# A change to a kernel

A Trainium2 kernel in Tile. Each change is traced through the code before it is run; then its result is given, and at the end why.

## The inputs

From the reference program:

~~~python
D_MODEL = 1024
BATCH = 1
SEQ = 1024
DEPTH = 1
GRID_W = 64
CTX_LEN = 256
NA_HEADS = 8
NA_DH = 64
NA_W = NA_HEADS * NA_DH
NA_KH = 8
NA_KW = 16
GDN_HEADS = 4
GDN_DK = 128
GDN_DV = 128
GDN_W = GDN_HEADS * GDN_DV
GDN_QKV_W = 2 * GDN_HEADS * GDN_DK + GDN_W
GDN_CHUNK = 64
CONV_K = 5
ROPE_AXIS_DIM = GDN_DK // 2
ROPE_BASE = 10000.0
EPS = 1e-6
MIX_W = NA_W + GDN_W
IN_WIDTHS = (NA_W, NA_W, NA_W, NA_W, GDN_QKV_W, GDN_W, 2 * GDN_HEADS, 2 * GDN_HEADS)
IN_DIM = sum(IN_WIDTHS)
IN_SPLITS = tuple(int(s) for s in np.cumsum(IN_WIDTHS)[:-1])
kernel_name = 'hybrid_natten_gdn_diffusion_block'
_drawn_inputs = setup_inputs
def setup_inputs(seed: int = 0) -> dict:
    key = jax.random.key(seed)
    ks = jax.random.split(key, 16)
    f32 = jnp.float32
    nrm = lambda kk, shape, s: jax.random.normal(kk, shape, f32) * s
    x = nrm(ks[0], (BATCH, SEQ, D_MODEL), 1.0)
    c = nrm(ks[1], (BATCH, D_MODEL), 1.0)
    ctx = nrm(ks[2], (BATCH, CTX_LEN, D_MODEL), 1.0)
    c_ctx = nrm(ks[3], (D_MODEL,), 1.0)
    w_ada = nrm(ks[4], (DEPTH, D_MODEL, 3 * D_MODEL), 0.5 * D_MODEL ** -0.5)
    b_ada = nrm(ks[5], (DEPTH, 3 * D_MODEL), 0.01)
    g_pre = 1.0 + nrm(ks[6], (DEPTH, D_MODEL), 0.02)
    g_post = 1.0 + nrm(ks[7], (DEPTH, D_MODEL), 0.02)
    w_in = nrm(ks[8], (DEPTH, D_MODEL, IN_DIM), D_MODEL ** -0.5)
    conv_w = nrm(ks[9], (DEPTH, CONV_K, GDN_QKV_W), CONV_K ** -0.5)
    rpb = nrm(ks[10], (DEPTH, NA_HEADS, 2 * NA_KH - 1, 2 * NA_KW - 1), 0.1)
    A_log = jnp.log(jax.random.uniform(ks[11], (DEPTH, 2, GDN_HEADS), f32, 1.0, 16.0))
    dt = jnp.exp(jax.random.uniform(ks[12], (DEPTH, 2, GDN_HEADS), f32,
                                    math.log(1e-3), math.log(1e-1)))
    dt_bias = dt + jnp.log(-jnp.expm1(-dt))
    gdn_norm_w = 1.0 + nrm(ks[13], (DEPTH, GDN_DV), 0.02)
    w_out = nrm(ks[14], (DEPTH, MIX_W, D_MODEL), MIX_W ** -0.5)
    return {'x': x, 'c': c, 'ctx': ctx, 'c_ctx': c_ctx, 'w_ada': w_ada, 'b_ada': b_ada,
            'g_pre': g_pre, 'g_post': g_post, 'w_in': w_in, 'conv_w': conv_w, 'rpb': rpb,
            'A_log': A_log, 'dt_bias': dt_bias, 'gdn_norm_w': gdn_norm_w, 'w_out': w_out}
def setup_inputs(seed=0):
    import zlib
    import numpy as np
    out = dict(_drawn_inputs(seed))
    spreads = {}
    factors = {'b_ada': 4.821, 'g_pre': 6.551, 'g_post': 8.0, 'rpb': 8.0, 'gdn_norm_w': 8.0}
    for name, (base, spread) in spreads.items():
        noise = np.random.default_rng([zlib.crc32(name.encode()), seed]).standard_normal(out[name].shape)
        drawn = base * np.exp(spread * noise) if base else spread * noise
        out[name] = jnp.asarray(drawn.astype(out[name].dtype))
    for name, factor in factors.items():
        out[name] = (out[name] * factor).astype(out[name].dtype)
    return out
~~~

## The kernel

This version passes the check below. Parts that the changes do not touch are left out, as marked.

~~~python
import math
from contextlib import ExitStack
import ml_dtypes
import numpy as np
import concourse.bass as bass
import concourse.tile as tile
from concourse import mybir
from concourse._compat import with_exitstack
F32 = mybir.dt.float32
F32R = mybir.dt.float32r
I32 = mybir.dt.int32
AF = mybir.ActivationFunctionType
ALU = mybir.AluOpType
AX = mybir.AxisListType
PSUM = bass.MemoryType.PSUM
DRAM = bass.MemoryType.DRAM
P = 128
D = 1024
S = 1024
CT = 256
KC = 8
EPS = 1e-6
NEG = -1.0e30
NCOLS = (24, 32, 32, 24)
KCOL0 = (0, 8, 24, 40)
GCOL0 = (8, 0, 0, 0)
CTYPE = (0, 1, 1, 2)
GW = 497
RPB_FRONT = 136
RPB_LEN = 136 + 3720 + 136
SKEW = RPB_LEN + 240
# ... lines 32 to 70 left out
MOFF = {}
# ... lines 72 to 76 left out
MTOT = _o
W_PARTS = ([((1288, 248), (4096, 16)), ((0, P), (512, P)), ((1024, 264),)]
           + [((c, P),) for c in [1536] + [P * j + o for j in range(1, 4) for o in (0, 512, 1536)]
              + [2048 + P * j for j in range(12)] + [3584 + P * j for j in range(4)]])
W_OFF = {}
# ... lines 82 to 85 left out
def by_partition(w):
    return w.reshape(KC, P, -1).transpose(1, 0, 2)
def layout_inputs(inp):
# ... lines 89 to 110 left out
    return {k: np.ascontiguousarray(v) for k, v in arrays.items()}
def bc(ap, shape):
    return ap.to_broadcast(shape)
W_ORDER = [0, 3, 1, 2, 4, 5, 6, 7]
class K:
    def __init__(self, tc, I, out, dbg=None):
        self.tc, self.nc, self.I, self.out = tc, tc.nc, I, out
        self.dbg = dbg or {}
        self.na_first = None
        self.gm = {}
        self.gate = self.after = None
    def order(self, r, before):
        self.tc.add_manual_dep(r.ins, before, mybir.DependencyInfo(mybir.DependencyClass.NoSync,
                               mybir.DependencyReason.DATA), reason="order on a queue")
    def load(self, dst, src, gate=None):
        r = self.nc.sync.dma_start(dst, src)
        self.last_load = r.ins.name
        gate = gate or self.gate
        if gate:
            self.order(r, gate)
    def dump(self, name, ap):
        if name in self.dbg:
            self.nc.sync.dma_start(self.dbg[name], ap)
    def rsqrt(self, pool, x, n, tag, eps):
        y = pool.tile([P, n], F32, name=f"rq_y_{tag}", tag=f"rq_y{n}")
        self.nc.gpsimd.tensor_scalar(y, x, eps, None, ALU.add)
        self.nc.gpsimd.tensor_tensor(y, y, bc(self.mhalf, [P, n]), ALU.pow)
        return y
    def setup(self, ctx):
        tc, nc, I = self.tc, self.nc, self.I
        self.cp = ctx.enter_context(tc.tile_pool(name="cp", bufs=1, side="left"))
        self.dp = ctx.enter_context(tc.tile_pool(name="dp", bufs=1, space=DRAM))
        cp = self.cp
        c128 = cp.tile([P, 3 * P + 2], F32, name="c128")
# ... lines 145 to 149 left out
        self.cols = cp.tile([P, 117], F32, name="cols")
        self.gg_dram = self.dp.tile([1, D], F32, name="gg_dram")
        self.nwh = cp.tile([P, 1], F32, name="nwh")
        self.ones = cp.tile([P, 1], F32, name="ones")
        nc.gpsimd.memset(self.ones, 1.0)
        self.mhalf = cp.tile([P, 1], F32, name="mhalf")
        nc.gpsimd.memset(self.mhalf, -0.5)
    def phase0(self):
        tc, nc, I = self.tc, self.nc, self.I
        cp = self.cp
        self.hh = self.hp.tile([P, KC, S], F32R, name="hh")
        self.hl = self.hp.tile([P, KC, S], F32R, name="hl")
        self.chh = self.hp.tile([P, KC, CT], F32R, name="chh")
        self.chl = self.hp.tile([P, KC, CT], F32R, name="chl")
        np_, vp, ps = self.np, self.vp, self.ps
        self.v_dram = self.dp.tile([4, 64, 4, 512], F32, name="v_dram")
        self.gates = np_.tile([P, 10, 16], F32, name="gates")
        self.vcx = np_.tile([P, 2, 512], F32, name="vcx")
        with tc.tile_pool(name="p0", bufs=1, side="right", reuse_waits="tile") as p0:
            vt = p0.tile([P, P], F32, name="vt")
            nc.sync.dma_start(vt[:117], I["vecs"])
            pv = ps.tile([P, 512], F32, name="pv", tag="ta", bufs=3)
# ... lines 172 to 175 left out
            th = p0.tile([P, 16], F32, name="th")
            sc = self.sc = self.np.tile([P, 8, 32], F32, name="sc")
# ... lines 178 to 182 left out
            ss = p0.tile([P, 4], F32, name="ss")
            raw = p0.tile([P, KC, 512], F32, name="raw")
            xt = {}
            g0, g1 = [2, 3, 4, 5], [6, 7, 8, 9]
            def chain(dst, src):
                self.load(dst, src)
                self.gate = self.last_load
            def load_x(t):
                x = p0.tile([P, D], F32, name=f"x{t}", tag="x", bufs=4)
                chain(x, I["x"][(t - 2) * P:(t - 1) * P, :])
                sq = p0.tile([P, D], F32, name=f"sq{t}", tag="sq", bufs=1)
                nc.scalar.activation(sq, x, AF.Square, accum_out=ss[:, t - 2:t - 1])
                xt[t] = x
            def norms(ts, rb, ss):
                n = len(ts)
                r = self.rsqrt(p0, ss, n, f"x{ts[0]}", D * EPS)
                rr = p0.tile([P, D], F32, name=f"rr{ts[0]}", tag="sq", bufs=1).rearrange("p (a b) -> p a b", b=P)
                nc.vector.tensor_scalar(rr[:, :n, :], bc(r[:, :n].unsqueeze(2), [P, n, P]), float(D) ** 0.5, None, ALU.mult)
                pt = ps.tile([P, 512], F32, name=f"prr{ts[0]}", tag="tb", bufs=2)
                for i in range(n):
                    nc.tensor.transpose(pt[:, i * P:(i + 1) * P], rr[:, i, :], self.ident)
                nc.scalar.copy(rb, pt[:, :n * P])
            def turn(t, k):
                tag, bufs = (("ta", 3), ("pj", 3))[k > 0]
                pt = ps.tile([P, 4, P], F32, name=f"pt{t}_{k}", tag=tag, bufs=bufs)
                for i in range(4):
                    nc.tensor.transpose(pt[:, i, :], xt[t][:, (k + i) * P:(k + i + 1) * P], self.ident)
                return pt
            def modulate(rw, hi, lo, k, w, rb, alt=True):
                m = hi.shape[-1]
                a, b = am[:, k, w:w + 1], ab[k // 2][:, 0, k % 2, w:w + 1]
                nc.vector.scalar_tensor_tensor(rw, rw, a, rb[:, :m], ALU.mult, ALU.mult)
                if k % 2 and alt:
                    nc.scalar.activation(rw, rw, AF.Identity, bias=b)
                    nc.scalar.copy(hi, rw)
                    nc.gpsimd.tensor_tensor(lo, rw, hi.bitcast(F32), ALU.subtract)
                else:
                    nc.scalar.activation(hi, rw, AF.Identity, bias=b)
                    nc.vector.scalar_tensor_tensor(lo, rw, b, hi.bitcast(F32), ALU.add, ALU.subtract)
# ... lines 222 to 225 left out
            rbt = lambda nm: p0.tile([P, 512], F32, name=f"rb{nm}", tag="rb", bufs=2)
            rb = rbt("a")
            am = p0.tile([P, 8, 2], F32, name="am")
            ab = []
            wt = {c: p0.tile([P, KC, 2 * P], F32R, name=f"wqk_{c}") for c in "hl"}
            wv = ([], [])
            wqk = [tuple([w[:, k, P * i:P * i + P] for k in range(KC)] for w in wt.values()) for i in range(2)]
            at = lambda nm, tag, b: ps.tile([P, 512], F32, name=nm, tag=tag, bufs=b)
# ... lines 234 to 236 left out
            def ada(q):
                par = at(f"par{q}", "tb", 2)
                for k2 in range(0, KC, 2):
                    wa = p0.tile([P, 2, 2, 256], F32, name=f"wada{q}{k2}", tag="wada", bufs=7)
# ... lines 241 to 254 left out
                rows = p0.tile([P, 512], F32, name=f"rows{q}", tag="rows", bufs=1)
# ... lines 256 to 261 left out
                abh = p0.tile([P, 2, 2, 2], F32, name=f"ab{q}")
# ... lines 263 to 271 left out
            def products(q):
                ks = range(2 * q, 2 * q + 2)
                for t in g0:
                    self.mm_tok(pvs[t][:, :264], wv, 0, 264, self.nat_tok(t - 2), ks)
                for i in range(2):
                    if i == 0 and q + 1 in (3,):
                        self.after = sels[q + 1]
                    self.mm_qk(pqk[i], wqk[i], i, 0, ks)
            def load_rows(src, nm, ss, tag, bufs):
                for i in range(src.shape[0] // P):
                    x = p0.tile([P, D], F32, name=f"xr{nm}{i}", tag=tag, bufs=bufs)
                    chain(x, src[i * P:i * P + P, :])
                    nc.scalar.activation(x, x, AF.Square, accum_out=ss[:, i:i + 1])
            def load_t(src, nm, tag, bufs, kk):
                r = []
                for k in range(0, KC, kk):
                    w = p0.tile([P, kk, D // kk], F32, name=f"xt{nm}{k}", tag=tag, bufs=bufs)
                    chain(w, src[:, k:k + kk, :])
                    r.extend(w[:, j, :] for j in range(kk))
                return r
            def gate_w(c0):
                w = [p0.tile([P, KC, P], F32, name=f"wg{c0}{c}", tag="wada", bufs=7).bitcast(F32R) for c in "hl"]
                for k in (0, 4):
                    self.load_w(self.wp, c0, P, f"gz{c0}{k}", load=chain, ks=range(k, k + 4), dst=[v[:, k:k + 4, :] for v in w])
                return [[v[:, k, :] for k in range(KC)] for v in w]
# ... lines 297 to 301 left out
            ss1, ssc = (p0.tile([P, n], F32, name=f"ss{n}_") for n in (4, 2))
# ... lines 303 to 340 left out
        self.g_dram = self.dp.tile([P, SKEW], F32, name="g_dram")
# ... lines 342 to 345 left out
        self.gate = None
    def res_gate(self, cv, ps, q):
        nc, I = self.nc, self.I
        n = 256 * q
        st = lambda nm: self.wp.tile([P, 512], F32, name=nm, tag="st", bufs=4)
        par = ps.tile([P, 512], F32, name=f"parg{q}", tag="ta", bufs=3)[:, :256]
# ... lines 352 to 360 left out
        rows = cv.tile([P, 256], F32, name=f"growg{q}", tag="grow", bufs=1)
# ... lines 362 to 366 left out
        pg = ps.tile([P, 512], F32, name=f"pg{q}", tag="ta", bufs=3)
# ... lines 368 to 371 left out
    def load_w(self, pool, c0, n, tag, bufs=(3, 4, 4), halves=2, load=None, ks=None, dst=None):
# ... lines 373 to 375 left out
        for k0 in [ks[0]] if ks else range(0, KC, kk):
            wt = lambda c, dt, nb: pool.tile([P, 528], dt, name=f"w{c}_{tag}_{k0}", tag=f"w{c}", bufs=nb)[
# ... lines 378 to 389 left out
    def mm_chan(self, ps, w, hh, hl, t0, n, perm=False, ks=range(KC)):
# ... lines 391 to 403 left out
    def mm_tok(self, ps, w, c0, n, xsel, ks=range(KC)):
        nc = self.nc
        his, los = w
        for k in ks:
            wh, wl = his[k][:, c0:c0 + n], los[k][:, c0:c0 + n]
            xh, xl = xsel(k)
            nc.tensor.matmul(ps, xh, wh, start=(k == 0), stop=False)
            nc.tensor.matmul(ps, xl, wh, start=False, stop=False)
            nc.tensor.matmul(ps, xh, wl, start=False, stop=(k == KC - 1))
    def nat_tok(self, t):
        return lambda k: (self.hh[:, k, t * P:(t + 1) * P], self.hl[:, k, t * P:(t + 1) * P])
    def ctx_tok(self, t):
        return lambda k: (self.chh[:, k, t * P:(t + 1) * P], self.chl[:, k, t * P:(t + 1) * P])
    def values(self, pool, w, n, tiles):
        for t in tiles:
            sel = self.nat_tok(t - 2) if t >= 2 else self.ctx_tok(t)
            pv = self.ps.tile([P, 512], F32, name=f"pv{t}_{n}", tag="pj", bufs=3)
            self.mm_tok(pv[:, :264], w, 0, 264, sel)
            self.values_out(t, n, pv)
    def values_out(self, t, n, pv):
        nc = self.nc
        m = 264 if n == 0 else 248
        if t >= 2:
            vt = self.wp.tile([P, 512], F32, name=f"vt{t}_{n}", tag="st", bufs=4)
# ... lines 428 to 435 left out
    def mm_qk(self, ps, w, i, gr, ks=range(KC)):
        if gr == 2:
            self.mm_chan(ps[:, :CT], w, self.chh, self.chl, 0, CT, ks=ks)
        elif i:
            self.mm_chan(ps, w, self.hh, self.hl, 512 * gr, 512, ks=ks)
        else:
            self.mm_chan(ps.rearrange("p (t a c) -> p t a c", t=4, a=8), w, self.hh, self.hl, 512 * gr, 512, perm=True,
                         ks=ks)
    def qk_out(self, p, i, gr, src):
# ... lines 445 to 447 left out
        hi, lo = (self.wp.tile([P, 512], F32R, name=f"s{c}_{'qk'[i]}{p}{gr}", tag="st", bufs=4)[:, :n] for c in "hl")
# ... lines 449 to 456 left out
    def na_proj(self, ap, ps, pairs):
        for p in pairs:
            for i in range(2):
                w = self.load_w(self.wp, 512 * i + P * p, P, f"n{'qk'[i]}{p}")
                for gr in (2, 0, 1)[1 - i:]:
                    pq = ps.tile([P, 512], F32, name=f"p{'qk'[i]}{p}_{gr}", tag="pj", bufs=3)
                    self.mm_qk(pq, w, i, gr)
                    self.qk_out(p, i, gr, pq)
                    yield
            yield from self.gate_proj(ap, ps, p, 1536 + P * p)
    def gate_proj(self, ap, ps, j, c0, w=None):
        nc = self.nc
        w = w or self.load_w(self.wp, c0, P, f"gz{j}")
        for gr in range(2):
            pz = ps.tile([P, 512], F32, name=f"pz{j}_{gr}", tag="pj", bufs=3)
            self.mm_chan(pz, w, self.hh, self.hl, 512 * gr, 512)
            z = self.wp.tile([P, 512], F32, name=f"st_z{j}{gr}", tag="st", bufs=4)
            nc.scalar.activation(z, pz, AF.Tanh, scale=0.5)
            nc.vector.scalar_tensor_tensor(z, z, 1.0, pz, ALU.add, ALU.mult)
            nc.sync.dma_start(self.z_dram[P * j:P * j + P, 512 * gr:512 * gr + 512], z)
            yield
    def na_load(self, na, p):
        nc = self.nc
        if p % 2 == 0:
            na = self.pf
        qk = []
        for hh in range(2):
            r0 = P * p + 64 * hh
            kk = na.tile([P, S + CT], F32, name=f"kk{p}_{hh}", tag=f"kk{hh}")
            for i in range(2):
                self.load(kk[64 * i:64 * i + 64], self.qk_dram[i, r0:r0 + 64, S:])
            qs = []
            for i, c in enumerate("hl"):
                q = na.tile([P, S], F32, name=f"q{c}{p}_{hh}", tag=f"q{c}{hh}")
                for j in range(2):
                    self.load(q[64 * j:64 * j + 64], self.qk_dram[i, r0:r0 + 64, :S])
                qs.append(q)
            qk.append((tuple(q.bitcast(F32R) for q in qs), kk.bitcast(F32R)))
        gd = self.g_dram[:, :]
        gts = []
        for hh in range(2):
            gt = na.tile([P, GW], F32, name=f"gt{p}_{hh}", tag=f"gt{hh}")
            base = RPB_FRONT + (2 * p + hh) * 465 + 3 * 31 + 7
            self.load(gt, bass.AP(gd.tensor, gd.offset + base, [[SKEW, P], [1, GW]]))
            gts.append(gt)
        vv = na.tile([P, 2 * S], F32, name=f"vv{p}", tag="vv").rearrange("p (t n d) -> p t n d", t=4, n=4)
        vd = self.v_dram.rearrange("n c r d -> (c r) n d")
        for ct in range(4):
            c0, n = 4 * KCOL0[ct], 4 * NCOLS[ct]
            self.load(vv[:n, ct], vd[c0:c0 + n, :, P * p:P * p + P])
        return qk, gts, vv
    def pe(self, r):
        if self.last_pe:
            self.order(r, self.last_pe)
        self.last_pe = r.ins.name
    def na_attn(self, na, ps):
        nc = self.nc
        def load(p):
            qk, gts, vv = self.na_pairs.pop(p) if p in self.na_pairs else self.na_load(na, p)
            self.na_first = self.na_first or self.last_load
            zs = na.tile([P, S], F32, name=f"zs{p}", tag="zs", bufs=1)
            self.load(zs, self.z_dram[P * p:P * p + P, :])
            self.na_last = self.last_load
            return qk, gts, vv, zs
        self.gms, self.gmi = [self.nw.tile([P, 640], F32, name=f"gm{i}") for i in range(3)], 0
# ... lines 522 to 527 left out
        def values(j):
            p, rt, ct = units[j]
            if ct == 0:
                po[p, rt] = ps.tile([P, 4, P], F32, name=f"po{p}_{rt}", tag="po", bufs=1)
# ... lines 532 to 535 left out
            rs = self.nw.tile([P, 8], F32, name=f"rs{p}_{rt}", tag="rs", bufs=2)
            nc.vector.tensor_scalar(rs, sums[p, rt].rearrange("p a b -> p (a b)"), 2.0, None, ALU.mult)
            nc.vector.reciprocal(rs, rs)
            rb[j] = self.nw.tile([P, 640], F32, name=f"rb{p}_{rt}", tag="pt", bufs=3)[:, :512].rearrange(
                "p (a b) -> p a b", a=8)
            nc.gpsimd.tensor_copy(rb[j], bc(rs.unsqueeze(2), [P, 8, 64]))
        def end(j):
            p, rt, _ = units[j]
            pt = ps.tile([P, 512], F32, name=f"prt{p}_{rt}", tag="po", bufs=1)
# ... lines 545 to 554 left out
            if p == 2:
                self.clock += 4
                w = [self.pf.tile([P, n], F32, name=f"early_{t}", tag=t)[:, :D]
# ... lines 558 to 563 left out
        for i in range(2 * len(units) + 3):
            if i < 2 * len(units):
                j, hh = divmod(i, 2)
                p, rt, ct = units[j]
                if (ct, hh) == (0, 0):
                    sums[p, rt] = self.nw.tile([P, 4, 2], F32, name=f"sums{p}_{rt}", tag="sums", bufs=2)
                scores[i] = self.na_scores(ps, p, rt, ct, hh, pairs[p], sums[p, rt])
                if p < 3 and (rt, ct, hh) == (0, 2, 0):
                    self.gate = self.scan_loads if p == 0 else None
                    pairs[p + 1] = load(p + 1)
                    self.gate = None
            if i >= 3 and i % 2:
                values((i - 3) // 2)
            yield
            if 1 <= i <= 2 * len(units):
                turned[divmod(i - 1, 2)] = self.na_turn(ps, *scores.pop(i - 1))
            if i >= 4 and i % 8 == 2:
                end((i - 4) // 2)
            self.split_piece(1, 2)
            yield
    def split_w(self, k, hi, lo):
        self.wo[k] = (hi.bitcast(F32R), lo.bitcast(F32R))
        self.split_later(self.I["w_out"][k * P:(k + 1) * P, :], hi, lo)
    def split_later(self, src, hi, lo):
        self.pieces.extend((src[:, o:o + 512], hi[:, o:o + 512], lo[:, o:o + 512]) for o in (0, 512))
        self.load_pieces()
    def load_pieces(self):
        while self.pieces and len(self.staged) < 2:
            src, hi, lo = self.pieces.pop(0)
            self.nraw += 1
            raw = self.g3.tile([P, 512], F32, name=f"raw{self.nraw}", tag="wor", bufs=2)
            self.load(raw, src, self.na_last)
            self.staged.append((self.clock, raw, hi, lo))
    def split_piece(self, n=1, wait=0):
        nc = self.nc
        self.clock += 1
        for _ in range(n):
            if not self.staged or self.clock - self.staged[0][0] < wait:
                return
            _, raw, hi, lo = self.staged.pop(0)
            self.order(nc.scalar.copy(hi.bitcast(F32R), raw), self.last_exp)
            nc.gpsimd.tensor_tensor(lo.bitcast(F32R), raw, hi, ALU.subtract)
            self.load_pieces()
    def split_m(self, k, z):
        nc = self.nc
        if k == 3:
            w = self.g3.tile([P, 18, P], F32, name=f"m{k}", tag="kq", bufs=2).rearrange("p t c -> p (t c)")
            hi, lo = w[:, :D], w[:, D:2 * D]
        else:
            hi, lo = (self.g3.tile([P, 10, P], F32, name=f"m{c}{k}", tag="kt", bufs=2).rearrange("p t c -> p (t c)")[:, :D]
                      for c in "hl")
        nc.scalar.copy(hi.bitcast(F32R), z)
        nc.vector.tensor_tensor(lo.bitcast(F32R), z, hi, ALU.subtract)
        self.ms[k] = (hi.bitcast(F32R), lo.bitcast(F32R))
    def na_scores(self, ps, p, rt, ct, hh, pair, sums):
        nc = self.nc
        u = 4 * rt + ct
        nco = NCOLS[ct]
        n, m = 12 * nco, 4 * nco
        mo = MOFF[(rt, CTYPE[ct])]
        gt = pair[1][hh]
        gv = bass.AP(gt.tensor, gt[:, (4 * (1 - rt)) * 31 + GCOL0[ct]:].offset,
                     [list(gt.ap[0]), [4 * 31, 3], [1, nco], [31, 4]])
        if ct != 2:
            self.gm[hh] = self.gms[self.gmi % 3]
            self.gmi += 1
            r = nc.gpsimd.tensor_tensor(self.gm[hh][:, 384 - n:384].rearrange("p (n c r) -> p n c r", c=nco, r=4), gv,
                                    self.mk[:, mo:mo + n].rearrange("p (n c r) -> p n c r", c=nco, r=4), ALU.add)
            self.last_gm = r.ins.name
        gm = self.gm[hh]
        sc = ps.tile([P, 1024], F32, name=f"sc{p}_{u}_{hh}", tag="sc", bufs=1)
        pl, pc = sc[:, :512], sc[:, 512:768]
        qs, kk = pair[0][hh]
        for i, a in enumerate(qs):
            self.pe(nc.tensor.matmul(pc, a[:, u * P:(u + 1) * P], kk[:, S:S + CT], start=(i == 0), stop=(i == 1)))
        kv = kk[:, 256 * rt:256 * rt + 768].rearrange("p (n f) -> p n f", f=256)[:, :, 4 * KCOL0[ct]:4 * KCOL0[ct] + m]
        for i, a in enumerate(qs):
            self.pe(nc.tensor.matmul(pl[:, 512 - n:].rearrange("p (n f) -> p n f", f=m), a[:, u * P:(u + 1) * P], kv,
                                     start=(i == 0), stop=(i == 1)))
        nm = self.nw.tile([P, 1], F32, name=f"nm{p}_{u}_{hh}", tag="nm", bufs=4)
        pt = self.nw.tile([P, 640], F32, name=f"pt{p}_{u}_{hh}", tag="pt", bufs=3)
        nc.vector.tensor_tensor_reduce(pt[:, 384 - n:], sc[:, 512 - n:768], gm[:, 384 - n:], -1.0, 3.0e38, ALU.add, ALU.min, nm)
        self.last_exp = nc.scalar.activation(pt[:, 384 - n:], pt[:, 384 - n:], AF.Exp, bias=nm, scale=-1.0,
                                             accum_out=sums[:, ct, hh:hh + 1]).ins.name
        return f"{p}_{u}_{hh}", m, pt
    def na_turn(self, ps, nm, m, pt):
        nc = self.nc
        pc = ps.tile([P, 256], F32, name=f"tc{nm}", tag="tc", bufs=1)
        pl = ps.tile([P, 384], F32, name=f"tr{nm}", tag="tr", bufs=1)
        for cc in range(2):
            self.pe(nc.tensor.transpose(pc[:, cc * P:(cc + 1) * P], pt[:, 384 + cc * P:384 + (cc + 1) * P], self.ident))
        tcx = self.nw.tile([P, 2, P], F32, name=f"tcx{nm}", tag="tcx", bufs=3)
# ... lines 656 to 659 left out
        tl = self.nw.tile([P, 384], F32, name=f"tl{nm}", tag="tl", bufs=3)
# ... lines 661 to 676 left out
    def phase2(self):
        tc, nc, I = self.tc, self.nc, self.I
        ps = self.ps
        with tc.tile_pool(name="cv", bufs=1, side="right", reuse_waits="tile") as cv:
            self.yd = {}
            rope = cv.tile([P, 1536], F32, name="rope")
            nc.sync.dma_start(rope, I["rope"])
            self.ssq = self.cp.tile([P, 4, 8], F32, name="ssq")
            self.fill, self.ready = self.projections(cv), []
            kq, conv, toks = {}, {}, {}
            def step(h, c):
# ... lines 688 to 702 left out
                else:
                    for t0 in (0, 2, 6):
                        n = 2 if t0 == 0 else 4
                        pt = ps.tile([P, 4, P], F32, name=f"vtp{h}_{t0}", tag="tb", bufs=2)
                        for t in range(t0, t0 + n):
                            nc.tensor.transpose(pt[:, t - t0, :], conv["V"][:, self.col(t):self.col(t) + P], self.ident)
                        vs = self.wp.tile([P, 512], F32, name=f"vs{h}_{t0}", tag="st", bufs=4).rearrange("p (t c) -> p t c", t=4)
# ... lines 710 to 712 left out
            for h in range(4):
# ... lines 714 to 719 left out
                if h > 1:
                    blocks = self.inv_groups((h - 2,), lambda nm, n: cv.tile([P, n], F32, name=nm, tag=nm[:2]))
# ... lines 722 to 727 left out
    def projections(self, pool):
        for h in range(1, 4):
            yield from self.gate_proj(pool, self.ps, 4 + h, 3584 + P * h)
        yield from self.na_proj(pool, self.ps, [1])
        w = self.load_w(self.wp, [(1024, 264)], 264, "nv0", halves=4)
        for t in range(2, 12, 2):
            self.values(pool, w, 0, [t % 10, t % 10 + 1])
            yield
        self.ready.append(True)
        yield from self.na_proj(pool, self.ps, [2, 3])
    def conv(self, cv, ps, chunk, tag, has_ctx):
        nc = self.nc
        w = self.load_w(self.wp, 2048 + P * chunk, P, f"g{tag}")
        xp = cv.tile([P, 1286], F32, name=f"xp_{tag}", tag="xp", bufs=2)
        acc = cv.tile([P, 1282], F32, name=f"acc_{tag}", tag="acc", bufs=3)
# ... lines 743 to 747 left out
        if has_ctx:
            pc = ps.tile([P, 512], F32, name=f"gpc_{tag}", tag="pj", bufs=3)
            self.mm_chan(pc[:, :CT], w, self.chh, self.chl, 0, CT)
            nc.scalar.copy(xp[:, 2:258], pc[:, :CT])
        for gr in range(2):
            pl = ps.tile([P, 512], F32, name=f"gpl_{tag}{gr}", tag="pj", bufs=3)
# ... lines 754 to 764 left out
    def col(t):
        return t * P if t < 2 else t * P + 2
    def qk_tok(self, cv, ps, h, qa, ka, rope):
        nc, col = self.nc, self.col
        toks = []
        for which, acc in ((1, qa), (0, ka)):
            groups = ((2, 4), (6, 4)) if which else ((0, 2), (2, 4), (6, 4))
            first, m = groups[0][0], 10 - 2 * which
            ss = self.ssq[:, h, :] if which else cv.tile([P, m], F32, name=f"ss{h}", tag="ss", bufs=2)
            pts = []
            for t0, n in groups:
                pt = ps.tile([P, 4, P], F32, name=f"tp{h}_{which}_{t0}", tag="ta", bufs=3)
                for t in range(t0, t0 + n):
                    nc.tensor.transpose(pt[:, t - t0, :], acc[:, col(t):col(t) + P], self.ident)
                tok = cv.tile([P, 4, P], F32, name=f"tok{h}_{which}_{t0}", tag="tok", bufs=6)
                if which:
                    nc.scalar.copy(tok, pt)
                for t in range(n):
                    sq = cv.tile([P, P], F32, name=f"sq{h}_{which}{t0 + t}", tag="sq", bufs=1)
# ... lines 784 to 787 left out
            for t0, n, pt, tok in pts:
# ... lines 789 to 791 left out
                if t0:
                    rot = cv.tile([P, 4, P], F32, name=f"rot{h}_{which}{t0}", tag="sr", bufs=2)
# ... lines 794 to 803 left out
    def qk_back(self, cv, ps, h, toks):
        nc = self.nc
        kq = cv.tile([P, 18, P], F32, name=f"kq{h}", tag="kq", bufs=1)
        for which, t0, n, tok in toks[2:] + toks[:2]:
            pb = ps.tile([P, 4, P], F32, name=f"tb{h}_{which}_{t0}", tag="tb", bufs=2)
# ... lines 809 to 816 left out
    def gate_prep(self, vp, ps):
        tc, nc, I = self.tc, self.nc, self.I
        gt = self.gates
        T = lambda nm, pool=vp: pool.tile([P, 4, 2, 10], F32, name=nm)
        cp = self.cp
        gv = lambda lo: gt[:, :, lo:lo + 8].rearrange("p t (d h) -> p h d t", d=2)
        sm = vp.tile([P, 2, 4, 2], F32, name="sm")
# ... lines 824 to 848 left out
        ea = vp.tile([P, 4, 2], F32, name="ea")
        nc.scalar.activation(ea, sm[:, 0], AF.Exp)
        nc.vector.scalar_tensor_tensor(v8(g), v8(y), -1.0, b8(ea), ALU.mult, ALU.mult)
        pg = ps.tile([P, 512], F32, name="pgc", tag="ta", bufs=3)
# ... lines 853 to 865 left out
        pgt = ps.tile([P, 512], F32, name="pgt", tag="ta", bufs=3)
        nc.tensor.transpose(pgt[:80, :P], fl(gc), self.ident)
        gct = vp.tile([P, P], F32, name="gct", tag="sq")[:80]
        nc.vector.tensor_copy(gct, pgt[:80, :P])
        self.gc_dram = self.dp.tile([80, P], F32, name="gc_dram")
        nc.sync.dma_start(self.gc_dram, gct)
    def delta_front(self, g3, ps, h, kq):
        nc = self.nc
        gcd = self.gc_dram[:, :]
        for t0 in range(0, 10, 2):
            em = g3.tile([P, 2, 2, P], F32, name=f"em{h}_{t0}", tag="em", bufs=5)
# ... lines 877 to 883 left out
            pk = ps.tile([P, 2, 2, P], F32, name=f"pk{h}_{t0}", tag="ta", bufs=3)
# ... lines 885 to 890 left out
            pm = g3.tile([P, 2, 2, P], F32, name=f"pm{h}_{t0}", tag="pm", bufs=2)
            qe = g3.tile([P, 2, 2, P], F32, name=f"qe{h}_{t0}", tag="qe", bufs=2) if t0 else None
# ... lines 893 to 907 left out
    def inv_load(self, g, ab):
        nc = self.nc
        n = min(120, 320 - 120 * g)
        nc.sync.dma_start(ab[:n], self.ab_dram[120 * g:120 * g + n])
        ab = ab[:n].rearrange("p (a b) -> p a b", a=32)
        return ab
    def inv_groups(self, gs, tile):
        abs_ = [self.inv_load(g, tile(f"ab{g}", S)) for g in gs]
        vbs = [tile(f"vb{g}", S) for g in gs]
        tb = tile(f"tb{gs[0]}", 256 * len(gs))
        yield
        yield from self.inv_blocks(gs, abs_, vbs, [tb[:, 256 * i:256 * i + 256] for i in range(len(gs))])
    def inv_blocks(self, gs, abs_, vbs, tbs):
# ... lines 921 to 938 left out
        for g, vb in zip(gs, vbs):
            self.yd[g] = self.dp.tile([vb.shape[0], 32, 32], F32, name=f"yd{g}")
            nc.sync.dma_start(self.yd[g], vb)
    def inv_merge(self, g3, ps, h):
        nc = self.nc
        pm = []
        for d in range(2):
            pool, tag = (g3, f"pm{d}") if h % 2 else (self.pf, f"kk{d}")
            pm.append(pool.tile([P, 10, P], F32, name=f"pmf{h}_{d}", tag=tag))
            nc.sync.dma_start(pm[d][0:96], self.pm_dram[h][0:96, d])
        vl = g3.tile([P, S], F32, name=f"vl{h}", tag="vl", bufs=1)
        nc.gpsimd.memset(vl, 0.0)
        vd, ld = (g3.tile([P, 2, 10, 32], F32, name=f"{c}d{h}", tag=f"{c}d", bufs=1) for c in "vl")
        for b in range(4):
            g, i = divmod(8 * h + 2 * b, 12)
            nc.sync.dma_start(vl[32 * b:32 * b + 20], self.yd[g][10 * i:10 * i + 20].rearrange("t j i -> t (j i)"))
        tm = [g3.tile([P, 10, P], F32, name=f"tm{h}_{d}", tag="tm", bufs=3) for d in range(2)]
        xo = g3.tile([P, 10, 64], F32, name=f"xo{h}", tag="xo", bufs=1)
        for w in tm:
            nc.gpsimd.memset(w, 0.0)
        nc.gpsimd.memset(xo, 0.0)
        yield
        vx = g3.tile([P, 1280], F32, name=f"vx{h}", tag="z2", bufs=1)[:, :S]
        flat = lambda w: w.rearrange("p d t c -> p (d t c)")
        nc.vector.transpose(vx, vl)
        nc.vector.transpose(flat(vd), vx.rearrange("p (j s) -> p s j", s=32)[:, :20])
        nc.vector.transpose(flat(ld), flat(vd))
        for b in range(4):
            sl = slice(32 * b, 32 * b + 32)
            cp = nc.scalar.copy
            cp(tm[0][sl, :, sl], vd[sl, 0])
            cp(tm[1][sl, :, sl], ld[sl, 1])
            cs = slice(32 * (b % 2), 32 * (b % 2) + 32)
            nc.scalar.copy(xo[sl, :, cs], ld[sl, 0] if b < 2 else vd[sl, 1])
        zt = g3.tile([P, 2, 10, 32], F32, name=f"zt{h}", tag="zt", bufs=1)
        for d in range(2):
            pz = ps.tile([P, 10, 32], F32, name=f"tz{h}_{d}", tag="ta", bufs=3)
            for t in range(10):
                for b in (0, 2):
                    s1, s2 = slice(32 * b, 32 * b + 32), slice(32 * b + 32, 32 * b + 64)
                    nc.tensor.matmul(pz[s2, t, :], pm[d][s1, t, s2], ld[s1, d, t, :], start=True, stop=True,
                                     tile_position=(32 * b, 32 * b + 32))
            for b in (0, 2):
                s2 = slice(32 * b + 32, 32 * b + 64)
                nc.scalar.copy(zt[s2, d], pz[s2])
        yield
        for d in range(2):
            pu = ps.tile([P, 10, 32], F32, name=f"tu{h}_{d}", tag="tb", bufs=2)
            where = [(r, r + c - 1) for r in (1, 3) for c in (0, 1) if (r, c) != ((3, 1), (1, 0))[d]]
            for t in range(10):
                for r, c in where:
                    s2, sc = slice(32 * r, 32 * r + 32), slice(32 * c, 32 * c + 32)
                    a, b = (zt, vd) if c < r else (vd, zt)
                    nc.tensor.matmul(pu[sc, t, :], a[s2, d, t, :], b[s2, d, t, :], start=True, stop=True,
                                     tile_position=(32 * r, 32 * c))
            for r, c in where:
                sc, so = slice(32 * c, 32 * c + 32), slice(32 * (c ^ 1), 32 * (c ^ 1) + 32)
                dst = tm[d][sc, :, so] if (c < r) == (d == 0) else xo[sc, :, 32:64] if c < r else xo[sc, :, 0:32]
                nc.vector.tensor_scalar(dst, pu[sc], -1.0, None, ALU.mult)
        yield
        z2 = g3.tile([P, 2, 10, 64], F32, name=f"z2{h}", tag="z2", bufs=1)
        A, B = slice(0, 64), slice(64, 128)
        parts = [(d, t0, 5) for d in range(2) for t0 in (0, 5)]
        for d, t0, n in parts:
            pz = ps.tile([P, 8, 64], F32, name=f"tz2{h}_{d}{t0}", tag="ta", bufs=3)
            for t in range(n):
                lo = xo[A, t0 + t, :] if d == 0 else tm[1][A, t0 + t, A]
                nc.tensor.matmul(pz[B, t, :], pm[d][A, t0 + t, B], lo, start=True, stop=True, tile_position=(0, 64))
            nc.scalar.copy(z2[B, d, t0:t0 + n], pz[B, :n])
        yield
        for t0 in (0, 5):
            pus = [ps.tile([P, 8, 64], F32, name=f"tu2{h}_{d}{t0}", tag="tb", bufs=2) for d in range(2)]
            for t in range(5):
                nc.tensor.matmul(pus[0][A, t, :], z2[B, 0, t0 + t, :], tm[0][B, t0 + t, B], start=True, stop=True,
                                 tile_position=(64, 0))
                nc.tensor.matmul(pus[1][B, t, :], xo[B, t0 + t, :], z2[B, 1, t0 + t, :], start=True, stop=True,
                                 tile_position=(64, 64))
            nc.vector.tensor_scalar(tm[0][A, t0:t0 + 5, B], pus[0][A, :5], -1.0, None, ALU.mult)
            nc.vector.tensor_scalar(tm[1][B, t0:t0 + 5, A], pus[1][B, :5], -1.0, None, ALU.mult)
        yield
        for d in range(2):
            nc.sync.dma_start(self.tm_dram[h][:, d], tm[d])
    def delta_load(self, g3, h):
        nc = self.nc
        tl = lambda nm, n, b: g3.tile([P, n, P], F32, name=f"{nm}{h}", tag=nm, bufs=b)
        kq, v, kt_, tm, qe = tl("kq", 18, 2), tl("v", 10, 2), tl("kt", 10, 2), tl("tm", 20, 2), tl("qe", 16, 1)
        for i, (dst, src) in enumerate(((tm, self.tm_dram[h]), (v, self.vt_dram[h]), (kt_, self.kt_dram[h]),
                                        (kq, self.kq_dram[h]), (qe, self.qe_dram[h]))):
            if h or i >= 4:
                self.gate = self.na_first
            self.load(dst, src)
        self.gate = None
        if h == 0:
            self.scan_loads = self.last_load
            self.rho = self.rsqrt(self.cp, self.ssq.rearrange("p h t -> p (h t)"), 32, "rho", 4 * EPS)
            self.rho2 = self.cp.tile([P, 32], F32, name="rho2")
            nc.gpsimd.tensor_tensor(self.rho2, self.rho, self.rho, ALU.mult)
        return kq, v, kt_, *(w.rearrange("p (d t) c -> p d t c", d=2) for w in (tm, qe))
    def delta_scan(self, g3, ps):
        ends = iter(())
# ... lines 1039 to 1041 left out
        for h in range(4):
            ops, st, seen = nxt, [None, None], set()
            o = g3.tile([P, 8, P], F32, name=f"o{h}", tag="o", bufs=2)
            self.ovar = g3.tile([P, 8], F32, name=f"ovar{h}", tag="ovar", bufs=2)
            chain = [ps.tile([P, 512], F32, name=f"pa{h}_{d}", tag=f"pa{d}", bufs=1)[:, :P] for d in range(2)]
            for i in range(10):
                if i == 3 and h < 3:
                    nxt = self.delta_load(g3, h + 1)
                if (h, i) == (3, 1):
                    w = [g3.tile([P, n, P], F32, name=f"early_{t}", tag=t, bufs=2).rearrange("p t c -> p (t c)")
# ... lines 1052 to 1060 left out
    def delta_step(self, g3, ps, h, i, ts, ops, st, chain, o, seen, ends):
        nc = self.nc
        kq, v, kt_, tm, qe = ops
# ... lines 1064 to 1067 left out
        for d, t, pa in dirs:
            if i < 9:
                kd.append(g3.tile([P, P], F32, name=f"kd{nm[d]}", tag="kdt", bufs=3))
# ... lines 1071 to 1074 left out
            if d:
                vb = g3.tile([P, P], F32, name=f"vb{nm[d]}", tag="vbt", bufs=2)
# ... lines 1077 to 1079 left out
            if i:
                self.pe(nc.tensor.matmul(pa, kq[:, t, :], st[d], start=True, stop=True))
                y.append(g3.tile([P, P], F32, name=f"y{nm[d]}", tag="yt", bufs=2))
# ... lines 1083 to 1085 left out
        def by_queries():
            for (d, t, pa), s in zip(dirs, old):
                self.pe(nc.tensor.matmul(po[:, d, 0, :], kq[:, t + 8, :], s, start=True, stop=True))
# ... lines 1089 to 1093 left out
        if i == 2:
            next(ends, None)
            po = self.po = ps.tile([P, 2, 2, P], F32, name=f"pos{h}", tag="os", bufs=1)
        for d, t, pa in dirs:
            self.pe(nc.tensor.matmul(pa, tm[:, d, t, :], y[d], start=True, stop=True))
            vn.append(g3.tile([P, P], F32, name=f"vn{nm[d]}", tag="vnt", bufs=4))
# ... lines 1100 to 1106 left out
        if i < 9:
            for d, t, pa in dirs:
                self.pe(nc.tensor.matmul(pa, kd[d], vn[d], start=True, stop=True))
                sn = g3.tile([P, P], F32, name=f"s{nm[d]}", tag=f"st{d}", bufs=3)
# ... lines 1111 to 1131 left out
    def squares(self, g3, h, o, ts):
        for t in ts:
            sq = g3.tile([P, P], F32, name=f"osq{h}_{t}", tag="osq", bufs=1)
            self.nc.scalar.activation(sq, o[:, t, :], AF.Square, accum_out=self.ovar[:, t:t + 1])
    def delta_end(self, g3, ps, h, o):
        nc = self.nc
        zg = g3.tile([P, S], F32, name=f"zg{h}", tag="zg", bufs=1)
# ... lines 1139 to 1147 left out
        for gr in range(2):
# ... lines 1149 to 1151 left out
            pt = ps.tile([P, 4, P], F32, name=f"ot{h}_{gr}", tag="os", bufs=1)
# ... lines 1153 to 1165 left out
    def phase4(self, p4, ps, last):
        nc, I = self.nc, self.I
        g3 = self.g3
        tl = lambda c, k: p4.tile([P, D], F32, name=f"{c}{k}")
        gt = lambda tag, n: g3.tile([P, n, P], F32, name=f"fin{tag}", tag=tag, bufs=2).rearrange("p t c -> p (t c)")
# ... lines 1171 to 1173 left out
        raws = self.pf.tile([P, 2 * S], F32, name="mr", tag="vv")
        raws = [raws[:, :D], raws[:, D:]] + [p4.tile([P, D], F32, name=f"mr{i}") for i in range(2)]
# ... lines 1176 to 1182 left out
        def split_in():
            for i, k in enumerate(ms):
                raw = raws[i % 4]
                mh, ml = (tl(c, k).bitcast(F32R) for c in ("mh", "ml"))
                self.order(nc.scalar.copy(mh, raw), self.last_exp)
                nc.vector.tensor_tensor(ml, raw, mh.bitcast(F32), ALU.subtract)
                self.ms[k] = (mh, ml)
                if i + 4 < len(ms):
                    load_m(i + 4)
                yield
        tags = ["sc", "sc", "tc", "tr", "po", "pa0", "pa1", "os"]
        xs = []
        def products(py, t, n, ks):
            tt, nn = slice(t * P, (t + 1) * P), slice(512 * n, 512 * n + 512)
            for k in ks:
                (mh, ml), (wh, wl) = self.ms[k], self.wo[k]
                nc.tensor.matmul(py, mh[:, tt], wh[:, nn], start=(k == W_ORDER[0]), stop=False)
                nc.tensor.matmul(py, ml[:, tt], wh[:, nn], start=False, stop=False)
                nc.tensor.matmul(py, mh[:, tt], wl[:, nn], start=False, stop=(k == W_ORDER[-1]))
        for tg in range(0, 8, 4):
            tns = [(t, n) for t in range(tg, tg + 4) for n in range(2)]
            pys = {}
            def new(tn, tag):
                t, n = tn
                if tag != "sc":
                    pys[tn] = ps.tile([P, 512], F32, name=f"py{t}_{n}", tag=tag, bufs=1)
                elif n == 0:
                    w = ps.tile([P, 1024], F32, name=f"py{t}", tag=tag, bufs=1)
                    pys[t, 0], pys[t, 1] = w[:, :512], w[:, 512:]
            rest = W_ORDER
            if tg == 0:
# ... lines 1214 to 1219 left out
                for i, k in enumerate(W_ORDER[:6]):
# ... lines 1221 to 1225 left out
                    if i == 3:
                        self.split_w(7, g3.tile([P, 8, P], F32, name="wh7", tag="o", bufs=2).rearrange(
# ... lines 1228 to 1231 left out
                ggb = g3.tile([P, D], F32, name="ggb", tag="zg", bufs=1)
# ... lines 1233 to 1238 left out
                w = g3.tile([P, 16, P], F32, name="finx", tag="qe", bufs=1).rearrange("p t c -> p (t c)")
# ... lines 1240 to 1249 left out
    def out_tile(self, p4, t, py, ggb, x, y):
        nc, I = self.nc, self.I
        nc.sync.dma_start(x, I["x"][t * P:(t + 1) * P, :])
        ss = p4.tile([P, 2], F32, name=f"yss{t}", tag="yss", bufs=2)
# ... lines 1254 to 1257 left out
        v = p4.tile([P, 1], F32, name=f"yv{t}", tag="yv", bufs=2)
# ... lines 1259 to 1264 left out
    def phase_a2(self):
        tc, ps = self.tc, self.ps
        with tc.tile_pool(name="a2", bufs=1, side="right", reuse_waits="tile") as ap:
            ready = self.ready
            buf = lambda nm, tag, n: self.pf.tile([P, n], F32, name=f"{nm}_{tag}", tag=tag)
            def blocks():
                vv = buf("ab", "vv", 2 * S)
                yield from self.inv_groups((2,), lambda nm, n: buf("tb2", "qh0", n) if n < S else vv[:, :S] if "ab" in nm
                                           else vv[:, S:])
                self.mk = self.pf.tile([P, MTOT], mybir.dt.bfloat16, name="mk")
                self.load(self.mk, self.I["masks"])
                while len(ready) < 4:
                    yield
                self.na_pairs = {0: self.na_load(None, 0)}
                yield
            def merges():
                for h in range(4):
                    while (8 * h + 7) // 12 not in self.yd:
                        yield
                    yield from self.inv_merge(ap, ps, h)
                    ready.append(h)
                    yield
# ... lines 1287 to 1289 left out
            for _ in range(3):
                next(pr)
            for _ in pr:
                for i, (g, r) in enumerate(zip(gens, (3, 3))):
                    credit[i] += r
                    while credit[i] > 0:
                        if i:
                            with tc.high_priority(offset=200):
# ... lines 1298 to 1308 left out
    def phase_b(self):
        tc = self.tc
        g3 = self.g3
        self.wo, self.ms, self.pieces, self.staged, self.clock, self.nraw = {}, {}, [], [], 0, 0
        self.last_pe = None
        with tc.tile_pool(name="bs", bufs=1, space=PSUM, reuse_waits="tile") as ps:
            sc = self.delta_scan(g3, ps)
            with tc.tile_pool(name="nw", bufs=1, side="left", reuse_waits="tile") as self.nw, \
                 tc.tile_pool(name="na", bufs=1, side="right", reuse_waits="tile") as na:
# ... lines 1318 to 1322 left out
            with tc.tile_pool(name="p4", bufs=1, side="right", reuse_waits="tile") as p4:
                self.phase4(p4, ps, sc)
    def run(self):
        tc = self.tc
        with ExitStack() as ctx:
            self.setup(ctx)
            dt = lambda nm, shape: self.dp.tile(shape, F32, name=nm)
# ... lines 1330 to 1335 left out
            self.qk_dram = self.dp.tile([2, 512, S + S + CT], F32, name="qk_dram")
# ... lines 1337 to 1339 left out
            with tc.tile_pool(name="np", bufs=1, side="right", reuse_waits="tile") as self.np, ExitStack() as fx:
                with tc.tile_pool(name="wp", bufs=1, side="left", reuse_waits="tile") as self.wp, \
                     tc.tile_pool(name="hp", bufs=1, side="left", reuse_waits="tile") as self.hp, \
                     tc.tile_pool(name="as", bufs=1, space=PSUM, reuse_waits="tile") as self.ps:
                    with tc.tile_pool(name="vp", bufs=1, side="right", reuse_waits="tile") as self.vp:
                        self.phase0()
                    self.phase2()
                    self.pf = fx.enter_context(tc.tile_pool(name="pf", bufs=1, side="right", reuse_waits="tile"))
                    self.phase_a2()
                with tc.tile_pool(name="g3", bufs=1, side="left", reuse_waits="tile") as self.g3:
                    self.phase_b()
@with_exitstack
def hybrid_kernel(ctx, tc, I, out, dbg=None):
    K(tc, I, out, dbg).run()
def kernel(**inputs):
    import concourse.bacc as bacc
    from concourse.bass_utils import run_bass_kernel_spmd
    nc = bacc.Bacc("TRN2", target_bir_lowering=False, num_devices=1)
    arrays = layout_inputs(inputs)
    I = {k: nc.dram_tensor(f"in_{k}", v.shape, mybir.dt.from_np(v.dtype), kind="ExternalInput").ap()
         for k, v in arrays.items()}
    out = nc.dram_tensor("out_y", (S, D), F32, kind="ExternalOutput").ap()
    with tile.TileContext(nc, schedule_with_timeline_sim=True) as tc:
        hybrid_kernel(tc, I, out)
    r = run_bass_kernel_spmd(nc, [{f"in_{k}": v for k, v in arrays.items()}], core_ids=[0])
    return r.results[0]["out_y"].reshape(1, S, D)
~~~

## The check

Each version is built for the chip and then run in the instruction-level simulator with its race detector on. The run must end, and the outputs must be finite and agree with the reference within bounds. A version can fail by a data race, a semaphore race, a deadlock, NaN or inf, wrong values, a read of memory that it has not written, or a refusal by the build. The simulator fills memory that was never written with NaN and refuses most reads of bytes that still belong to an earlier tile. Tile gives a tile its slot at its first write; tiles of one tag take their slots in the order in which the code first writes them, while other ready work may be reordered; a deadlock over slots is found when the kernel is built. The race detector takes semaphore waits and drains, with what follows from them, as order. Queue order serves between TensorE's matmuls and transposes, except in the row-tile case below; on another engine it does not order a compute instruction's write after an earlier compute instruction's read, whatever the distance. It also counts as data races, when nothing orders them, two engines on one PSUM bank and 32-partition quadrant, reads included; two matmuls from different row tiles of one tiling mode into one bank and quadrant; and two Pool instructions in which different Q7 cores both read or both write the same 16 partitions, the cores being counted from each operand's start partition. A wait on an engine's compute instruction covers its earlier compute instructions. Most reads of SBUF or PSUM bytes last written under another tensor's name are refused, padding included.

## Change 1, to the kernel above

~~~diff
--- before.py
+++ after.py
@@ -569,7 +569,7 @@
                     sums[p, rt] = self.nw.tile([P, 4, 2], F32, name=f"sums{p}_{rt}", tag="sums", bufs=2)
                 scores[i] = self.na_scores(ps, p, rt, ct, hh, pairs[p], sums[p, rt])
                 if p < 3 and (rt, ct, hh) == (0, 2, 0):
-                    self.gate = self.scan_loads if p == 0 else None
+                    self.gate = self.scan_loads
                     pairs[p + 1] = load(p + 1)
                     self.gate = None
             if i >= 3 and i % 2:
@@ -946,30 +946,29 @@
             pool, tag = (g3, f"pm{d}") if h % 2 else (self.pf, f"kk{d}")
             pm.append(pool.tile([P, 10, P], F32, name=f"pmf{h}_{d}", tag=tag))
             nc.sync.dma_start(pm[d][0:96], self.pm_dram[h][0:96, d])
-        vl = g3.tile([P, S], F32, name=f"vl{h}", tag="vl", bufs=1)
-        nc.gpsimd.memset(vl, 0.0)
-        vd, ld = (g3.tile([P, 2, 10, 32], F32, name=f"{c}d{h}", tag=f"{c}d", bufs=1) for c in "vl")
+        if h == 0:
+            self.vls = [self.pf.tile([P, S], F32, name=f"vl{i}", tag=f"q{c}") for i, c in enumerate(("l0", "h1"))]
+            self.tms = [g3.tile([P, 10, P], F32, name=f"tm{i}") for i in range(3)]
+            self.xo = g3.tile([P, 10, 64], F32, name="xo")
+            for w in (*self.vls, *self.tms, self.xo):
+                nc.gpsimd.memset(w, 0.0)
+        vl = self.vls[h % 2]
         for b in range(4):
             g, i = divmod(8 * h + 2 * b, 12)
             nc.sync.dma_start(vl[32 * b:32 * b + 20], self.yd[g][10 * i:10 * i + 20].rearrange("t j i -> t (j i)"))
-        tm = [g3.tile([P, 10, P], F32, name=f"tm{h}_{d}", tag="tm", bufs=3) for d in range(2)]
-        xo = g3.tile([P, 10, 64], F32, name=f"xo{h}", tag="xo", bufs=1)
-        for w in tm:
-            nc.gpsimd.memset(w, 0.0)
-        nc.gpsimd.memset(xo, 0.0)
+        vd, ld = (g3.tile([P, 2, 10, 32], F32, name=f"{c}d{h}", tag=f"{c}d", bufs=2) for c in "vl")
+        xo = self.xo
+        tm = [self.tms[h % 2], self.tms[2]]
         yield
-        vx = g3.tile([P, 1280], F32, name=f"vx{h}", tag="z2", bufs=1)[:, :S]
+        vx = self.pf.tile([P, S], F32, name=f"vx{h}", tag="ql1")
         flat = lambda w: w.rearrange("p d t c -> p (d t c)")
         nc.vector.transpose(vx, vl)
         nc.vector.transpose(flat(vd), vx.rearrange("p (j s) -> p s j", s=32)[:, :20])
         nc.vector.transpose(flat(ld), flat(vd))
+        cp = nc.scalar.copy
         for b in range(4):
             sl = slice(32 * b, 32 * b + 32)
-            cp = nc.scalar.copy
             cp(tm[0][sl, :, sl], vd[sl, 0])
-            cp(tm[1][sl, :, sl], ld[sl, 1])
-            cs = slice(32 * (b % 2), 32 * (b % 2) + 32)
-            nc.scalar.copy(xo[sl, :, cs], ld[sl, 0] if b < 2 else vd[sl, 1])
         zt = g3.tile([P, 2, 10, 32], F32, name=f"zt{h}", tag="zt", bufs=1)
         for d in range(2):
             pz = ps.tile([P, 10, 32], F32, name=f"tz{h}_{d}", tag="ta", bufs=3)
@@ -981,6 +980,11 @@
             for b in (0, 2):
                 s2 = slice(32 * b + 32, 32 * b + 64)
                 nc.scalar.copy(zt[s2, d], pz[s2])
+        for b in range(4):
+            sl = slice(32 * b, 32 * b + 32)
+            cs = slice(32 * (b % 2), 32 * (b % 2) + 32)
+            cp(xo[sl, :, cs], ld[sl, 0] if b < 2 else vd[sl, 1])
+            nc.gpsimd.tensor_copy(tm[1][sl, :, sl], ld[sl, 1])
         yield
         for d in range(2):
             pu = ps.tile([P, 10, 32], F32, name=f"tu{h}_{d}", tag="tb", bufs=2)
@@ -1028,8 +1032,8 @@
                 self.gate = self.na_first
             self.load(dst, src)
         self.gate = None
+        self.scan_loads = self.last_load
         if h == 0:
-            self.scan_loads = self.last_load
             self.rho = self.rsqrt(self.cp, self.ssq.rearrange("p h t -> p (h t)"), 32, "rho", 4 * EPS)
             self.rho2 = self.cp.tile([P, 32], F32, name="rho2")
             nc.gpsimd.tensor_tensor(self.rho2, self.rho, self.rho, ALU.mult)
~~~

### Trace

1. The diff, hunk by hunk.
- Hunk 1 (`na_attn`): `self.gate = self.scan_loads` now applies for p = 0, 1, 2; it adds NoSync queue edges to the loads of pairs 2 and 3.
- Hunk 2 (`inv_merge` head): `vl` becomes two persistent tiles in `pf`, tags `ql0` and `qh1`; `tm` becomes three persistent tiles `tm0..tm2` in `g3` (here the pool `a2`); `xo` is persistent; all are memset once at h = 0. `vd`, `ld` go to `bufs=2`. `vx` moves to `pf`, tag `ql1`. The `tm[1]` and `xo` copies leave the first loop.
- Hunk 3: those copies return after the `zt` loop; `tm[1]` is now written by `nc.gpsimd.tensor_copy`.
- Hunk 4 (`delta_load`): `scan_loads` is set for every h.

2. Slots in `pf` (`bufs=1`). Do the new tenants block `na_load(None, 0)`? That call uses tags `qh0`, `ql0`, `qh1`, `ql1`, each `[P, S]` F32, the same size as `vl0`, `vl1`, `vx`, so `pf` does not grow. `blocks()` holds `while len(ready) < 4: yield`. `ready` already has `True` from `projections`, which would release pair 0 after merge h = 2 if the count were that simple; then `qh0_1` (tag `qh1`) would be traced before h = 3 finishes with `vl1`. Test against the passing code: there `pm` for even h uses `kk{d}`, and odd h uses `pm{d}` in `g3`. The last even head is h = 2, which fits release after three merges: `True`, 0, 1, 2 makes four entries once `projections` has reached its `append`. So pair 0 may be traced before or during merge 3.

3. Follow that for each tag.
- `ql0`: `vl0` is last read by `nc.vector.transpose(vx, vl)` at h = 2, before the q tile takes the slot. No cycle.
- `qh1`: `vl1` is used at h = 3 (DMA in, transpose). It holds its slot from the memset at h = 0; the q load waits until the h = 3 transpose. That load sits on the sync queue, but Tile places it when the slot is free and the `vl` DMAs do not need pair 0.
- `ql1`: if `ql0_1` is written in code before `vx3`, then `vx3` waits for the last reader of pair 0's queries, in `na_attn` of `phase_b`. Those readers need the `bs` PSUM pool, which follows `as`, which merge 3 still uses. That would be a slot cycle.
Order in code: after `ready.append(2)` the merge yields once, runs the head of h = 3 to its first `yield`, and allocates `vx3` on the next step. `merges` gets credit 3 per step of `pr`; `vx3` comes two `next` calls after the append. Whether `blocks` runs in between depends on the position within the credit round and on how many yields of `projections` were consumed in `phase2`. Lines 714–727, 1287–1289 and 1298–1308 are left out, so neither `True` in `ready` at that moment nor the interleave can be fixed. If `True` is counted, a round of three `next` calls that ends on the append or one call after gives the cycle. This stays a possibility.

4. Persistent `vl`. Each head's DMA writes `vl[32*b:32*b+20]`, all S columns; rows 20..31 of each quadrant keep the memset zeros. h = 0, 2 use `vl0`; h = 1, 3 use `vl1`. The rewrite at h = 2 follows the h = 0 transpose on the same tile, a WAR that Tile tracks. The memset is written under the names `vl0`, `vl1` before any read.

5. Persistent `tm`. Are stale blocks from the previous head read? Blocks by (row quadrant, column quadrant).
- `tm[0]`: diagonals from `vd`; d = 0, `where` = (1,0), (1,1), (3,2); `c < r` writes `tm[0][sc, so]`: (0,1) and (2,3); the last stage writes `[A, B]`. The same set is fully overwritten per head, the lower blocks stay zero. The read `tm[0][B, t, B]` takes (2,2), (2,3), (3,3), fresh, and (3,2), zero.
- `tm[1]`: d = 1, `where` = (1,1), (3,2), (3,3); `c >= r` writes (1,0) and (3,2); the last stage writes `[B, A]`. The read `tm[1][A, t, A]` takes (0,0), (1,0), (1,1) fresh and (0,1) zero. `tm2` is shared by all heads; the write at h+1 follows the store `dma_start(self.tm_dram[h][:, d], tm[d])` as a tracked WAR.

6. Persistent `xo`. Copies: b=0 → rows 0..31, cols 0:32; b=1 → rows 32..63, cols 32:64; b=2 → rows 64..95, 0:32; b=3 → rows 96..127, 32:64. Vector writes: d=0, (1,1) → rows 32..63, 0:32; d=1, (3,2) → rows 64..95, 32:64. Never written: rows 0..31 cols 32:64, rows 96..127 cols 0:32, zero throughout. The moved copies still precede the reads in the `z2` and `pus` stages, and `vd`, `ld` are not modified in between.

7. Pool copies. `tm[1][sl, :, sl]` and `ld[sl, 1]` are SBUF, F32, 32 partitions, same start partition: legal for GpSimd, which has no PSUM operand here. The check counts cores from each operand's start partition. Copy b uses cores 0, 1 on partitions 32b..32b+31; the four copies touch disjoint partitions, so no pair among them shares 16 partitions. Neighbours: the memset of `tm2` starts at partition 0, so core 2 writes partitions 32..47, while copy b=1 writes them as core 0. They overlap in bytes of one tile, a WAW that Tile tracks; the Trainium skill, GPSIMD Engine Reference, says consecutive Pool instructions are not a barrier between cores. A chain also exists at h = 0 only in part: the copy waits on `ld` (Vector) ← `vl0` ← memset of `vl0`, which is issued before the `tm2` memset and does not cover it. So the order rests on Tile's tracked dependency. If the rule applies across different tiles, it also concerns other Pool work in this phase (`load_w` splits, lines left out, 128 partitions from 0), which would write partitions 32..47 as core 2, while copy b=1 writes them as core 0. Which Pool instructions interleave is not printed. A possible race. Copy b at h+1 uses the same cores as at h.

8. Removed memsets per head. Their waits were slot releases for `vl`, `tm`, `xo`; these are replaced by WAR edges on the persistent tiles of steps 4–6.

9. Space in `a2`. `vl` leaves (−4096 B); tag `z2` stays 5120 B through `z2`; `tm` 3 × 5120 B as before; `vd`, `ld` add 2 × 2560 B. Net +1024 B per partition; the total cannot be formed from the printed lines.

10. Gates. `scan_loads` names the last load of the most recently traced `delta_load`, always earlier in trace. Could a pair load behind the `qe` load (`bufs=1`) deadlock? `qe{h+1}`, traced at i = 3, waits for readers of `qe{h}` in later steps of head h. Those include matmuls chained by `self.pe` in trace order with the attention matmuls. Pair p+1 is loaded at unit (0, 2), its first scores come six units, 24 yields, later. A cycle needs a `qe{h}` reader traced after those scores; seven scan steps remain. The interleave (1318–1322) is left out. Possible, not shown.

11. Weighing. Values stay correct: every persistent block is either rewritten or stays zero. No fault is certain on the printed lines. Possible ones, by order met: the `ql1` cycle (step 3) and the gate cycle (step 10) at build, then the Pool core race (step 7). The riskiest new access is `vx3` on tag `ql1`, guarded only by `while len(ready) < 4`. The forecast is a pass, with deadlock the nearest alternative.

Verdict before the run: it passes the check (chance of passing: 52 in 100).

### Result

The version deadlocked.

~~~text
DeadlockException: Deadlock detected!
Tile qh0_1_5281 (needed by I-5282, InstDMACopy from kernel.py::126) is waiting for a slot of tag 'qh1' of pool 'pf' (bufs=1); all of that tag's slots are held by vl1_4388.
Tile vx3_5306 (needed by I-5307, InstStreamTranspose from kernel.py::965) is waiting for a slot of tag 'ql1' of pool 'pf' (bufs=1); all of that tag's slots are held by ql0_1_5284.
Tile qe1_5998 (needed by I-6003, InstDMACopy from kernel.py::126) is waiting for a slot of tag 'qe' of pool 'g3' (bufs=1); all of that tag's slots are held by qe0_5741.
Tile tm2_6807 (needed by I-6809, InstDMACopy from kernel.py::126) is waiting for a slot of tag 'tm' of pool 'g3' (bufs=2); all of that tag's slots are held by tm0_5740, tm1_5997.
Tile v2_6805 (needed by I-6810, InstDMACopy from kernel.py::126) is waiting for a slot of tag 'v' of pool 'g3' (bufs=2); all of that tag's slots are held by v0_5738, v1_5995.
Tile kt2_6806 (needed by I-6811, InstDMACopy from kernel.py::126) is waiting for a slot of tag 'kt' of pool 'g3' (bufs=2); all of that tag's slots are held by kt0_5739, kt1_5996.
Tile kq2_6804 (needed by I-6812, InstDMACopy from kernel.py::126) is waiting for a slot of tag 'kq' of pool 'g3' (bufs=2); all of that tag's slots are held by kq0_5737, kq1_5994.
Tile zg1_7361 (needed by I-7362, InstDMACopy from kernel.py::1143) is waiting for a slot of tag 'zg' of pool 'g3' (bufs=1); all of that tag's slots are held by zg0_6551.
If the tiles on a line above must be live at the same time, raise bufs= for their tag or give some of them another tag.
  line 1366, in kernel: with tile.TileContext(nc, schedule_with_timeline_sim=True) as tc:
~~~

## Trying a fix

Step 3 found it. `ql0_1_5284` holds `ql1` until pair 0's queries are read, after merge 3; `vx3_5306` needs that slot within merge 3. `qh0_1_5281` then waits for `vl1_4388`, whose last reader writes `vx3`. `vx` must return to `z2`, which pair 0 never takes.

~~~diff
--- before.py
+++ after.py
@@ -961,5 +961,5 @@
         tm = [self.tms[h % 2], self.tms[2]]
         yield
-        vx = self.pf.tile([P, S], F32, name=f"vx{h}", tag="ql1")
+        vx = g3.tile([P, 1280], F32, name=f"vx{h}", tag="z2", bufs=1)[:, :S]
         flat = lambda w: w.rearrange("p d t c -> p (d t c)")
         nc.vector.transpose(vx, vl)
~~~

`vx3` then waits only for readers of the previous head's `z2`, so `vl1` is read and `qh1` freed without pair 0. Both `z2` tenants take 5120 bytes, so the pool does not grow. What may still show is what the deadlock hid: the new gate behind `qe1`, and the Pool copies that start at partitions 32, 64 and 96, which count cores differently from neighbours starting at 0. Those two keep the odds near even. Chance of passing: 52 in 100.

The patched version passed the check.

The run confirms that the deadlock is gone and that no second fault appears in the check; the patched version was not run on a chip. The patch cures the fault. It gives up the separate `pf` slot for `vx`, so from head 1 on `vx` again waits for the previous head's `z2`. "`vx` must return to `z2`" is too strong: a guard in `blocks` that also waits for merge 3 would break this cycle too, though it was not run and the lines that interleave `blocks` with `merges` are left out.

## Why change 1 failed

The check's statement gives the rule: tiles of one tag are first written in the order in which the code writes them. In a one-slot tag each therefore waits for the last use of the one before, here a read. The guard `while len(ready) < 4` also counts the `True` from `projections`, so it can open with head 3 unfinished. The numbers in the messages show that it did: `qh0_1_5281` and `ql0_1_5284` come before `vx3_5306`. Before the change that was harmless, since head 3 took no `pf` tag: `pm` for odd h, `vl` and `vx` all came from the pool passed as `g3`, here `a2`.

On a chip. The build stops while the instructions are being ordered, so no program exists and nothing reaches a chip.

The trace in hindsight. Step 3 had the cycle but closed with "This stays a possibility", and step 11 forecast a pass. Step 2 had already read the odd and even `pm` placement as release "after three merges", which supports counting `True` and keeping head 3 out of `pf`. With `vx3` two `next` calls after `ready.append(2)`, two of three positions in a credit round give the fault if a round is three `next` calls; those lines are left out.

Step 3's `qh1` bullet, "the q load waits until the h = 3 transpose", did not add that this transpose itself needs `vx3`, which closes a shorter cycle.

Step 10's count holds: `u = 4 * rt + ct` gives eight units a pair, so unit 2 to unit 8 is six units, 12 trips, 24 yields. The lines behind the Pool race of step 7 and the gate cycle of step 10 stand unchanged in the patched version, which passed, so neither failed the check.

To carry over. When a change moves a temporary into a `bufs=1` tag that a later stage also allocates, count exactly what the releasing guard counts, find which tenant the code writes first, and check that no use of that tenant depends on the tenant that waits for its slot. A last use that is merely traced later is harmless: `vl1` is still read after `qh0_1` is traced in the patched version, and that version passed.
